# A change to a kernel

A Trainium2 kernel in Tile. Each change is traced through the code before it is run; then its result is given, and at the end why.

## The inputs

From the reference program:

~~~python
D_MODEL = 2048
BATCH = 1
SEQ = 256
DEPTH = 2
MEM_LEN = 256
HEAD_DIM = 128
MIX_W = D_MODEL
MEM_HEADS = 4
MEM_W = MEM_HEADS * HEAD_DIM
POOL_W = MIX_W - MEM_W
POOL_WINDOWS = (2, 4, 8, 16)
POOL_GROUPS = len(POOL_WINDOWS)
POOL_GC = POOL_W // POOL_GROUPS
NSA_W = MIX_W - MEM_W
NSA_HEADS = NSA_W // HEAD_DIM
NSA_KV_HEADS = 4
NSA_GROUP = NSA_HEADS // NSA_KV_HEADS
NSA_KV_W = NSA_KV_HEADS * HEAD_DIM
CMP_LEN = 32
CMP_STRIDE = 16
CMP_HID = 256
SEL_LEN = 64
SEL_TOPK = 16
WINDOW = 512
Q_CHUNK = 32
ROT_DIM = HEAD_DIM // 4
ROPE_THETA = 500000.0
NORM_EPS = 1e-6
FORCE_SCORE = 1e4
NEG_INF = -1e30
kernel_name = "yoco_pool_nsa_memory_hybrid"
_drawn_inputs = setup_inputs
def setup_inputs(seed: int = 0) -> dict:
    key = jax.random.key(seed)
    ks = jax.random.split(key, 20)
    n_a = DEPTH // 2
    n_b = DEPTH - n_a
    f32 = jnp.float32
    def w(k, shape, fan_in):
        return jax.random.normal(k, shape, f32) * (fan_in ** -0.5)
    def gain(k, shape):
        return 1.0 + 0.05 * jax.random.normal(k, shape, f32)
    x = jax.random.normal(ks[0], (BATCH, SEQ, D_MODEL), f32)
    mem = jax.random.normal(ks[1], (BATCH, MEM_LEN, D_MODEL), f32)
    offs = jax.random.randint(ks[2], (BATCH, 1), 0, 1024, dtype=jnp.int32)
    positions = (offs + jnp.arange(SEQ, dtype=jnp.int32)[None, :]).astype(jnp.int32)
    b_in_w = 2 * NSA_W + 3 * NSA_HEADS + 2 * MEM_W
    return {
        "x": x,
        "mem": mem,
        "positions": positions,
        "norm_g": gain(ks[3], (DEPTH, D_MODEL)),
        "mem_norm_g": gain(ks[4], (DEPTH, D_MODEL)),
        "w_mem_kv": w(ks[5], (DEPTH, D_MODEL, 2 * MEM_W), D_MODEL),
        "w_out": w(ks[6], (DEPTH, MIX_W, D_MODEL), MIX_W),
        "a_w_in": w(ks[7], (n_a, D_MODEL, 2 * POOL_W + 2 * MEM_W), D_MODEL),
        "a_w_pool": w(ks[8], (n_a, POOL_GROUPS, POOL_GC, POOL_GC), POOL_GC),
        "a_pool_scale": gain(ks[9], (n_a, POOL_W)),
        "b_w_in": w(ks[10], (n_b, D_MODEL, b_in_w), D_MODEL),
        "kv_norm_g": gain(ks[11], (D_MODEL,)),
        "w_kv": w(ks[12], (D_MODEL, 6 * NSA_KV_W), D_MODEL),
        "cmp_pe": 0.1 * jax.random.normal(ks[13], (2, CMP_LEN, HEAD_DIM), f32),
        "cmp_w1": w(ks[14], (2, CMP_LEN * HEAD_DIM, CMP_HID), CMP_LEN * HEAD_DIM),
        "cmp_w2": w(ks[15], (2, CMP_HID, HEAD_DIM), CMP_HID),
        "final_g": gain(ks[16], (D_MODEL,)),
    }
def setup_inputs(seed=0):
    import zlib
    import numpy as np
    out = dict(_drawn_inputs(seed))
    spreads = {}
    factors = {'mem_norm_g': 8.0, 'kv_norm_g': 8.0, 'cmp_pe': 4.576}
    for name, (base, spread) in spreads.items():
        noise = np.random.default_rng([zlib.crc32(name.encode()), seed]).standard_normal(out[name].shape)
        drawn = base * np.exp(spread * noise) if base else spread * noise
        out[name] = __import__('jax').numpy.asarray(drawn.astype(out[name].dtype))
    for name, factor in factors.items():
        out[name] = (out[name] * factor).astype(out[name].dtype)
    return out
~~~

## The kernel

This version passes the check below. Parts that the changes do not touch are left out, as marked.

~~~python
import math
from collections import deque
import numpy as np
import concourse.bass as bass
import concourse.tile as tile
from concourse import mybir
from concourse._compat import with_exitstack
F32 = mybir.dt.float32
F32R = mybir.dt.float32r
BF16 = mybir.dt.bfloat16
I32 = mybir.dt.int32
AF = mybir.ActivationFunctionType
ALU = mybir.AluOpType
AX = mybir.AxisListType
PSUM = bass.MemoryType.PSUM
DRAM = bass.MemoryType.DRAM
P = 128
S = 256
D = 2048
KT = D // P
HD = 128
SCALE = HD ** -0.5
EPS = 1e-6
NEG = -2.0 ** 100
POOL_WINDOWS = (2, 4, 8, 16)
NCMP = 15
MAGIC = 12582912.0
C_ID = 0
C_BT = C_ID + 128
BT_W = 144 + 128
C_M1 = C_BT + 4 * BT_W
C_MC = C_M1 + 256
C_RV = C_MC + 32
C_INV = C_RV + 2
C_N = C_INV + 16
def const_array():
    c = np.zeros((P, C_N), np.float32)
    c[:, C_ID:C_ID + 128] = np.eye(P, dtype=np.float32)
    t = np.arange(S)
    for gi, win in enumerate(POOL_WINDOWS):
        s_ = np.arange(S)[:, None]
        b = ((s_ <= t) & (s_ > t - win)) / np.minimum(t + 1, win) - (s_ == t)
        o = C_BT + gi * BT_W
        c[:, o:o + 144] = b[:128, :144]
        c[:, o + 144:o + BT_W] = b[128:, 128:]
    p = np.arange(P)[:, None]
    c[:, C_M1:C_M1 + 256] = np.where(np.arange(256)[None, :] <= p + 128, 0.0, NEG)
    n = np.arange(16)[None, :]
    for a in range(2):
        ok = (n < NCMP) & (16 * n + 31 <= p + 128 * a)
        c[:, C_MC + 16 * a:C_MC + 16 * a + 16] = np.where(ok, 0.0, NEG)
        c[:, C_RV + a] = (p[:, 0] + 128 * a) >= 31
    c[:, C_INV:C_INV + 16] = (500000.0 ** (-np.arange(16, dtype=np.float64) * 2.0 / 32)).astype(np.float32)[None, :]
    return c
@with_exitstack
def tile_trunk(ctx, tc, x, mem, positions, norm_g, mem_norm_g, w_mem_kv, w_out, a_w_in, a_w_pool,
               a_pool_scale, b_w_in, kv_norm_g, w_kv, cmp_pe, cmp_w1, cmp_w2, final_g, consts, out):
    nc = tc.nc
    V, A, G, T = nc.vector, nc.scalar, nc.gpsimd, nc.tensor
    def pool(name, bufs, **kw):
        return ctx.enter_context(tc.tile_pool(name=name, bufs=bufs, **kw))
    cp = pool("cp", 1)
    big = pool("big", 2)
    wr = pool("wr", 4)
    wsp = pool("wsp", 3)
    kvp = pool("kvp", 1)
    wk = pool("wk", 2)
    sm = pool("sm", 4)
    pj = pool("pj", 4, space=PSUM)
# ... lines 70 to 72 left out
    def f32(ap):
        return ap.bitcast(F32)
    bg = deque()
    def pump():
        moved, i = False, 0
        while i < len(bg):
            gen, beside = bg[i]
            if i and not beside:
                break
            try:
                next(gen)
                moved, i = True, i + 1
            except StopIteration:
                del bg[i]
        return moved
    def flush(upto=None):
        while bg and (upto is None or any(g is upto for g, _ in bg)):
            pump()
    def later(gen, beside=False):
        bg.append((gen, beside))
        return gen
    def natural():
        return wk.tile([P, 2, 512], F32, name="nat", tag="nat", bufs=3)
    def pst(name):
        return ms.tile([P, 512], F32, name=name, tag="ms")
    def qpair():
        return [wk.tile([P, S], F32R, name=f"q{i}", tag="q", bufs=8) for i in range(2)]
    def split_scaled(hi, lo, src, scale):
        A.activation(hi, src, AF.Copy, scale=scale)
        V.scalar_tensor_tensor(lo, src, scale, f32(hi), op0=ALU.mult, op1=ALU.subtract)
    def split(hi, lo, src, eng=None):
        A.copy(hi, src)
        (eng or V).tensor_tensor(out=lo, in0=src, in1=f32(hi), op=ALU.subtract)
    def mm3(o, s, m, start, stop, **kw):
        T.matmul(o, s[0], m[1], start=start, stop=False, **kw)
        T.matmul(o, s[0], m[0], start=False, stop=False, **kw)
        T.matmul(o, s[1], m[0], start=False, stop=stop, **kw)
    def wload(src, gain=None, dst=None):
        a, n = src.shape[1], src.shape[2]
        raw = wr.tile([P, 1024], F32, name="raw")[:, 0:a * n].rearrange("p (a n) -> p a n", n=n)
        nc.sync.dma_start(raw, src)
        wh, wl = dst or [wsp.tile([P, 1024], F32R, name=z)[:, 0:a * n].rearrange("p (a n) -> p a n", n=n)
# ... lines 115 to 121 left out
    def project(w, c0, nw, xs, gain=None, groups=None, pp=None, done=True, pre=None):
        wv = w.rearrange("(kt p) n -> p kt n", p=P)
        fresh = pp is None
        if fresh:
            pp = [pj.tile([P, 512], F32, name=f"pp{s}", tag="pp")[:, 0:nw] for s in range(2)]
        groups = list(range(KT // 2)) if groups is None else groups
        for i, kg in enumerate(groups):
            if pre:
                pre(kg)
            wt = wload(wv[:, 2 * kg:2 * kg + 2, c0:c0 + nw], gain[:, 2 * kg:2 * kg + 2] if gain is not None else None)
            for a in range(2):
                k = 2 * kg + a
                first = fresh and i == 0 and a == 0
                last = done and i == len(groups) - 1 and a == 1
                for s in range(2):
                    r = slice(s * P, (s + 1) * P)
                    mm3(pp[s], [z[:, r] for z in xs[k]], [z[:, a, :] for z in wt], first, last)
            pump()
        return pp
    def rstd_of(ss, name):
        n = ss.shape[1]
        v = cp.tile([P, n], F32, name=name + "_v")
        V.reduce_sum(v, ss, axis=AX.X)
        V.tensor_scalar(v, v, 1.0 / D, EPS, op0=ALU.mult, op1=ALU.add)
        r = cp.tile([P, n], F32, name=name)
        G.tensor_tensor(out=r, in0=v, in1=mhalf.to_broadcast([P, n]), op=ALU.pow)
        return r
    def big_pair(name):
        h = big.tile([P, KT, S], F32R, name=name + "h", tag="bigh")
        l = big.tile([P, KT, S], F32R, name=name + "l", tag="bigl")
        return [(h[:, k, :], l[:, k, :]) for k in range(KT)]
    def square_sum(src, acc):
        jk = wk.tile([P, 512], BF16, name="sqj", tag="sqj", bufs=1)[:, 0:src.shape[1]]
        A.activation(jk, src, AF.Square, accum_out=acc)
    def two_T(nat, k0, dst, gain=None):
        ps = pst("psT").rearrange("p (a s) -> p a s", s=S)
        n = len(dst)
        for a in range(n):
            for t in range(2):
                T.transpose(ps[:, a, t * P:(t + 1) * P], nat[:, t, (k0 + a) * P:(k0 + a + 1) * P], ident)
        for a in range(n):
            if gain is None:
                split(*dst[a], ps[:, a, :])
            else:
                split_scaled(*dst[a], ps[:, a, :], gain[:, a:a + 1])
    def rows_scaled(pp, r, nw):
        nat = natural()
        for t in range(2):
            A.activation(nat[:, t, 0:nw], pp[t][:, 0:nw], AF.Copy, scale=r[:, t:t + 1])
        return nat
    def silu_gate(pp, r, nw):
        gn = natural()
        for t in range(2):
            A.activation(gn[:, t, 0:nw], pp[t], AF.Silu, scale=r[:, t:t + 1])
        return gn
    def values(pp, r, vv):
        for t in range(2):
            split_scaled(vv[0][:, t, :], vv[1][:, t, :], pp[t], r[:, t:t + 1])
    def keys_T(nat, hi, lo):
        for h0 in (0, 2):
            ps = pst("psH").rearrange("p (a s) -> p a s", s=S)
            for a in range(2):
                for t in range(2):
                    T.transpose(ps[:, a, t * P:(t + 1) * P], nat[:, t, (h0 + a) * P:(h0 + a + 1) * P], ident)
            split(hi[:, h0:h0 + 2, :], lo[:, h0:h0 + 2, :], ps)
            yield
    def q_T(nat, h):
        ps = pst("psQ")[:, 0:S]
        for t in range(2):
            T.transpose(ps[:, t * P:(t + 1) * P], nat[:, t, h * P:(h + 1) * P], ident)
        q = qpair()
        split(q[0], q[1], ps)
        return q
    def gate_T(gn, h):
        ps = pst("psG")[:, 0:S]
        for t in range(2):
            T.transpose(ps[:, t * P:(t + 1) * P], gn[:, t, h * P:(h + 1) * P], ident)
        gt = wk.tile([P, S], F32, name="gt", tag="gt", bufs=5)
        A.copy(gt, ps)
        return gt
    def gated_out(o, gt, yh, yl):
        y = wk.tile([P, S], F32, name="yf", tag="yf", bufs=2)
        V.tensor_tensor(out=y, in0=o, in1=gt, op=ALU.mult)
        split(yh, yl, y, G)
    def mem_attention(qn, gn, kT, vv, ys):
        qs, gt = [], []
        for h in range(4):
            qs.append(q_T(qn, h))
            if h % 2:
                yield
        pms = {}
        def scores(h):
            sc = pst("scm").rearrange("p (t m) -> p t m", m=S)
            for t in range(2):
                r = slice(t * P, (t + 1) * P)
                mm3(sc[:, t, :], [z[:, r] for z in qs[h]], [z[:, h, :] for z in kT], True, True)
            mx = sm.tile([P, 2], F32, name="mmx")
            V.reduce_max(mx, sc, axis=AX.X)
            V.tensor_scalar(mx, mx, -SCALE, None, op0=ALU.mult)
            pm = wk.tile([P, 800], F32, name="pm", tag="pm", bufs=2)[:, 0:512].rearrange("p (t m) -> p t m", m=S)
            su = sm.tile([P, 2], F32, name="msu")
            for t in range(2):
                A.activation(pm[:, t, :], sc[:, t, :], AF.Exp, bias=mx[:, t:t + 1], scale=SCALE,
                             accum_out=su[:, t:t + 1])
            V.reciprocal(su, su)
            for t in range(2):
                V.tensor_scalar(pm[:, t, :], pm[:, t, :], su[:, t:t + 1], None, op0=ALU.mult)
            pms[h] = pm
        def transposed(h):
            ps = pst("ptm").rearrange("p (a s) -> p a s", s=S)
            for m in range(2):
                for t in range(2):
                    T.transpose(ps[:, m, t * P:(t + 1) * P], pms[h][:, t, m * P:(m + 1) * P], ident)
            pt = [wk.tile([P, 2, S], F32R, name=f"pA{i}", tag=f"pA{i}") for i in range(2)]
            split(*pt, ps)
            pms[h] = pt
        def outs(h):
            o = ot.tile([P, 512], F32, name="o_m", tag="ot")[:, 0:S]
            for m in range(2):
                mm3(o, [z[:, m, h * HD:(h + 1) * HD] for z in vv], [z[:, m, :] for z in pms[h]], m == 0, m == 1)
            gated_out(o, gt[h], *ys[h])
        scores(0)
        gt.append(gate_T(gn, 0))
        yield
        scores(1)
        gt.append(gate_T(gn, 1))
        yield
        gt.append(gate_T(gn, 2))
        gt.append(gate_T(gn, 3))
        yield
        for h in range(4):
            transposed(h)
            yield
            outs(h)
            if h + 2 < 4:
                scores(h + 2)
            yield
    cst = cp.tile([P, C_N], F32, name="cst")
    ident = cst[:, C_ID:C_ID + 128]
    nc.scalar.dma_start(ident, consts[:, C_ID:C_ID + 128])
    rows = wk.tile([92, 128], F32, name="rows", tag="pm", bufs=2)
    nc.scalar.dma_start(rows[0:32, :], mem_norm_g.rearrange("l (k p) -> (l k) p", p=P))
    nc.scalar.dma_start(rows[32:64, :], norm_g.rearrange("l (k p) -> (l k) p", p=P))
    nc.scalar.dma_start(rows[64:80, :], kv_norm_g.rearrange("(k p) -> k p", p=P))
    nc.scalar.dma_start(rows[80:92, :], a_pool_scale.rearrange("o (k p) -> (o k) p", p=P))
    perow = wk.tile([64, 128], F32, name="perow", tag="pm", bufs=2)
    nc.scalar.dma_start(perow, cmp_pe.rearrange("a l d -> (a l) d"))
    mask1 = cst[:, C_M1:C_M1 + 256]
    mask0 = cst[:, C_M1 + 128:C_M1 + 256]
    invf = cst[:, C_INV:C_INV + 16]
    mhalf = cp.tile([P, 1], F32, name="mhalf")
    G.memset(mhalf, -0.5)
    posi = cp.tile([P, 3], I32, name="posi")
    G.memset(posi, 0)
    wz = wk.tile([P, 512], BF16, name="wz", tag="sqj", bufs=1)
    V.memset(wz, 0.0)
    wo = ot.tile([P, 512], F32, name="wo", tag="ot")
    for i in range(7):
        T.matmul(wo, wz[:, 0:128], wz, start=i == 0, stop=i == 6)
    cols = cp.tile([P, 160], F32, name="cols")
    tp = pst("tp_cols")
    T.transpose(tp[:, 0:92], rows, ident[:92, :92])
    T.transpose(tp[:, 92:156], perow, ident[:64, :64])
    V.tensor_copy(cols[:, 0:156], tp[:, 0:156])
    memg = [cols[:, 0:16], cols[:, 16:32]]
    ng = [cols[:, 32:48], cols[:, 48:64]]
    kvg = cols[:, 64:80]
    psc = cols[:, 80:92]
    pecol = [cols[:, 92:124], cols[:, 124:156]]
    trig = cp.tile([P, 3, 2, 32], F32, name="trig")
    def rotary_tables():
        nc.gpsimd.dma_start(cst[:, 128:], consts[:, 128:])
        nc.gpsimd.dma_start(posi[:, 0:2], positions.rearrange("o (t p) -> p (o t)", p=P))
        for g in range(4):
            nc.gpsimd.dma_start(posi[16 * g:16 * g + NCMP, 2:3],
                                positions[0, 31:31 + 16 * NCMP - 15:16].rearrange("(n o) -> n o", o=1))
        yield
        yield
        posf = cp.tile([P, 3], F32, name="posf")
        V.tensor_copy(posf, posi)
        ang = wk.tile([P, 48], F32, name="ang", tag="rp1", bufs=1)
        kk = wk.tile([P, 48], F32, name="kk", tag="rp2", bufs=1)
        for a in range(3):
            V.tensor_scalar(ang[:, 16 * a:16 * a + 16], invf, posf[:, a:a + 1], None, op0=ALU.mult)
        V.tensor_scalar(kk, ang, 1.0 / (2 * math.pi), MAGIC, op0=ALU.mult, op1=ALU.add)
        V.tensor_scalar(kk, kk, -MAGIC, None, op0=ALU.add)
        yield
        rem = 2 * math.pi
        for bits in (5, 14, 22, None):
            piece = rem if bits is None else math.floor(rem * 2 ** bits) / 2 ** bits
            rem -= piece
            V.scalar_tensor_tensor(ang, kk, -piece, ang, op0=ALU.mult, op1=ALU.add)
        V.tensor_scalar(ang, ang, 3.1415925, -3.1415925, op0=ALU.min, op1=ALU.max)
        yield
        angv = ang.rearrange("p (a j) -> p a j", j=16)
        sn = cp.tile([P, 3, 16], F32, name="sn")
        A.activation(sn, angv, AF.Sin)
        hs = cp.tile([P, 3, 16], F32, name="hs")
        A.activation(hs, angv, AF.Sin, scale=0.5)
        V.tensor_tensor(out=hs, in0=hs, in1=hs, op=ALU.mult)
        V.tensor_scalar(trig[:, :, 0, 0:16], hs, -2.0, 1.0, op0=ALU.mult, op1=ALU.add)
        V.tensor_scalar(trig[:, :, 0, 16:32], hs, -2.0, 1.0, op0=ALU.mult, op1=ALU.add)
        V.tensor_scalar(trig[:, :, 1, 0:16], sn, -1.0, None, op0=ALU.mult)
        V.tensor_copy(trig[:, :, 1, 16:32], sn)
        yield
    def rope(v, h, a0, na, np_=P):
        cb = trig[:np_, a0:a0 + na, 0, :].unsqueeze(2).to_broadcast([np_, na, h, 32])
        sl = trig[:np_, a0:a0 + na, 1, 0:16].unsqueeze(2).to_broadcast([np_, na, h, 16])
        sh = trig[:np_, a0:a0 + na, 1, 16:32].unsqueeze(2).to_broadcast([np_, na, h, 16])
        t1 = wk.tile([P, 2, 4, 32], F32, name="rp1", tag="rp1", bufs=1)[:np_, 0:na, 0:h, :]
        t2 = wk.tile([P, 2, 4, 32], F32, name="rp2", tag="rp2", bufs=1)[:np_, 0:na, 0:h, :]
        V.tensor_tensor(out=t1, in0=v[:, :, :, 0:32], in1=cb, op=ALU.mult)
        V.tensor_tensor(out=t2[:, :, :, 0:16], in0=v[:, :, :, 16:32], in1=sl, op=ALU.mult)
        V.tensor_tensor(out=t2[:, :, :, 16:32], in0=v[:, :, :, 0:16], in1=sh, op=ALU.mult)
        V.tensor_tensor(out=v[:, :, :, 0:32], in0=t1, in1=t2, op=ALU.add)
    def heads(nat, n):
        return nat[:, :, 0:n * HD].rearrange("p t (h d) -> p t h d", d=HD)
    memT = big_pair("mt")
    mn = [kvp.tile([P, 2, 2, 512], F32, name=f"mn{i}", tag=("bk", "bv")[i]) for i in range(2)]
    mv = mem[0].rearrange("(t p) d -> p t d", p=P)
    mss = cp.tile([P, 2, 4], F32, name="mss")
    def mem_chunk(c):
        return mn[c // 2][:, c % 2]
    def pre_mem(kg):
        c = kg // 2
        if kg % 2 == 0:
            nc.sync.dma_start(mem_chunk(c), mv[:, :, c * 512:(c + 1) * 512])
        two_T(mem_chunk(c), 2 * (kg % 2), memT[2 * kg:2 * kg + 2])
    def mem_squares():
        yield
        yield
        yield
        for c in range(4):
            for t in range(2):
                square_sum(mem_chunk(c)[:, t, :], mss[:, t, c:c + 1])
            yield
    sq = later(mem_squares())
    kT0 = kvp.tile([P, 2, 4, S], F32R, name="ak", tag="ak")
    v0 = kvp.tile([P, 2, 2, 512], F32R, name="av", tag="av")
    kT0, v0 = [kT0[:, i] for i in range(2)], [v0[:, i] for i in range(2)]
    pp = project(w_mem_kv[0], 0, 512, memT, memg[0], pre=pre_mem)
    flush(sq)
    rm = rstd_of(mss, "rm")
    later(keys_T(rows_scaled(pp, rm, 512), *kT0))
    x0 = big_pair("x0")
    xv = x[0].rearrange("(t p) d -> p t d", p=P)
    xss = cp.tile([P, 2, 4], F32, name="xss")
    def x_transposes():
        for c in range(4):
            xn = natural()
            nc.sync.dma_start(xn, xv[:, :, c * 512:(c + 1) * 512])
            yield
            for j in range(2):
                k = 4 * c + 2 * j
                square_sum(xn[:, j, :], xss[:, j, c:c + 1])
                two_T(xn, 2 * j, x0[k:k + 2], ng[0][:, k:k + 2])
                yield
    later(rotary_tables())
    xt = later(x_transposes())
    pp = project(w_mem_kv[0], 512, 512, memT, memg[0])
    values(pp, rm, v0)
    kT1 = kvp.tile([P, 2, 4, S], F32R, name="bk", tag="bk")
    v1 = kvp.tile([P, 2, 2, 512], F32R, name="bv", tag="bv")
    kT1, v1 = [kT1[:, i] for i in range(2)], [v1[:, i] for i in range(2)]
    pp = project(w_mem_kv[1], 0, 512, memT, memg[1])
    later(keys_T(rows_scaled(pp, rm, 512), *kT1))
    pp = project(w_mem_kv[1], 512, 512, memT, memg[1])
    values(pp, rm, v1)
    flush()
    rx = rstd_of(xss, "rx")
    y0 = big_pair("y0")
    qn = rows_scaled(project(a_w_in[0], 3072, 512, x0), rx, 512)
    gn = silu_gate(project(a_w_in[0], 3584, 512, x0), rx, 512)
    later(mem_attention(qn, gn, kT0, v0, y0[12:]))
    def pooled(g, un, ds_, wps):
        bt = cst[:, C_BT + g * BT_W:C_BT + (g + 1) * BT_W]
        wpv = a_w_pool[0, g].rearrange("(a p) n -> p a n", p=P)
        for c in range(3):
            pool_, tags = (kvp, ("vc0", "vc1")) if c == 2 else (wk, ("pB0", "pB1"))
            dst = [pool_.tile([P, 512], F32R, name=f"wp{i}", tag=tags[i])[:, 0:384]
# ... lines 402 to 432 left out
    h1d = dr.tile([S, D], F32, name="h1d")
    h1v = h1d.rearrange("(t p) d -> p t d", p=P)
    ov = out[0].rearrange("(t p) d -> p t d", p=P)
    h1 = big_pair("h1")
    ss1 = cp.tile([P, 2, 4], F32, name="ss1")
    def h1_T(xr, c):
        yield
        for j in range(2):
            k = 4 * c + 2 * j
            two_T(xr, 2 * j, h1[k:k + 2])
            yield
# ... lines 444 to 458 left out
    bw = b_w_in[0]
    pp = project(bw, 3108, 512, h1, ng[1], groups=[0, 1, 2, 3, 4, 5], done=False)
    flush()
    pp = project(bw, 3108, 512, h1, ng[1], groups=[6, 7], pp=pp)
    r1 = rstd_of(ss1, "r1")
    nr1 = cp.tile([P, 2], F32, name="nr1")
    V.tensor_scalar(nr1, r1, -1.0, None, op0=ALU.mult)
    y1 = big_pair("y1")
    qn = rows_scaled(pp, r1, 512)
    gn = silu_gate(project(bw, 3620, 512, h1, ng[1]), r1, 512)
    later(mem_attention(qn, gn, kT1, v1, y1[12:]))
    kc = [kvp.tile([P, 4, 16], F32R, name=f"kc{i}") for i in range(2)]
    vs = kvp.tile([P, 2, 2, 512], F32R, name="vs", tag="ak")
    vw = kvp.tile([P, 2, 2, 512], F32R, name="vw", tag="av")
    vs, vw = [vs[:, i] for i in range(2)], [vw[:, i] for i in range(2)]
    vc = [kvp.tile([P, 4, HD], F32R, name=f"vc{i}", tag=f"vc{i}") for i in range(2)]
    def compress(idx, nat):
        zs = [kvp.tile([P, 32, 4, 16], F32R, name=f"z{i}", tag=("bk", "bv")[i]) for i in range(2)]
        pe = pecol[idx]
        for g in range(4):
            z = wk.tile([P, 800], F32, name="z", tag="pm", bufs=2)[:, 0:512].rearrange("p (l n) -> p l n", n=16)
            ps = pst("psC")[:, 0:S]
            for t in range(2):
                T.transpose(ps[:, t * P:(t + 1) * P], nat[:, t, g * P:(g + 1) * P], ident)
            G.memset(z[:, 16:32, 15:16], 0.0)
            pv = ps.rearrange("p (n l) -> p l n", l=16)
            V.tensor_tensor(out=z[:, 0:16, :], in0=pv, in1=pe[:, 0:16].unsqueeze(2).to_broadcast([P, 16, 16]), op=ALU.add)
            V.tensor_tensor(out=z[:, 16:32, 0:15], in0=pv[:, :, 1:16],
                            in1=pe[:, 16:32].unsqueeze(2).to_broadcast([P, 16, 15]), op=ALU.add)
            split(zs[0][:, :, g, :], zs[1][:, :, g, :], z)
            yield
        yield
        w1 = cmp_w1[idx].rearrange("(l p) n -> p l n", p=P)
        hp = ot.tile([P, 512], F32, name="hp", tag="ot")[0:64, 0:256]
        for lg in range(8):
            wt = wload(w1[:, 4 * lg:4 * lg + 4, :])
            for a in range(4):
                l = 4 * lg + a
                mm3(hp, [z[:, l, :, :] for z in zs], [z[:, a, :] for z in wt], l == 0, l == 31)
            yield
        hn = wk.tile([64, 256], F32, name="hn", tag="pm", bufs=2)
        A.activation(hn, hp, AF.Silu)
        yield
        ps = pst("hT")[:, 0:128].rearrange("p (a n) -> p a n", n=64)
        for a in range(2):
            T.transpose(ps[:, a, :], hn[:, a * P:(a + 1) * P], ident[:64, :64])
        hh = [wk.tile([P, 2, 64], F32R, name=f"hh{i}", tag=f"hh{i}", bufs=1) for i in range(2)]
        split(*hh, ps)
        w2 = wload(cmp_w2[idx].rearrange("(a p) n -> p a n", p=P))
        yield
        if idx == 0:
            o = ot.tile([P, 512], F32, name="kco", tag="ot")[0:64, 0:128]
            for a in range(2):
                mm3(o, [z[:, a, :] for z in hh], [z[:, a, :] for z in w2], a == 0, a == 1)
            kn = wk.tile([64, 128], F32, name="kn", tag="pm", bufs=2)
            V.tensor_copy(kn, o)
            rope(kn.unsqueeze(1).unsqueeze(1), 1, 2, 1, 64)
            yield
            yield
            ps = pst("kcT")[:, 0:64]
            T.transpose(ps, kn, ident[:64, :64])
            split(*kc, ps.rearrange("p (g n) -> p g n", n=16))
        else:
            o = ot.tile([P, 512], F32, name="vco", tag="ot")[0:16, :].rearrange("p (g d) -> p g d", d=HD)
            for g in range(4):
                n_ = slice(16 * g, 16 * g + 16)
                for a in range(2):
                    mm3(o[:, g, :], [z[:, a, n_] for z in hh], [z[:, a, :] for z in w2], a == 0, a == 1)
            split(vc[0][0:16], vc[1][0:16], o)
        yield
    kcn = rows_scaled(project(w_kv, 0, 512, h1, kvg), r1, 512)
    pp = project(w_kv, 512, 512, h1, kvg)
    flush()
    later(compress(0, kcn))
    vcn = rows_scaled(pp, r1, 512)
    values(project(w_kv, 1536, 512, h1, kvg), r1, vs)
    later(compress(1, vcn))
    values(project(w_kv, 2560, 512, h1, kvg), r1, vw)
    ksn = rows_scaled(project(w_kv, 1024, 512, h1, kvg), r1, 512)
    rope(heads(ksn, 4), 4, 0, 2)
    flush()
    kn = [kvp.tile([P, 4, 512], F32R, name=f"kn{i}", tag=("bk", "bv")[i]) for i in range(2)]
    later(keys_T(ksn, *[z[:, :, 0:256] for z in kn]))
    kwn = rows_scaled(project(w_kv, 2048, 512, h1, kvg), r1, 512)
    rope(heads(kwn, 4), 4, 0, 2)
    later(keys_T(kwn, *[z[:, :, 256:512] for z in kn]))
    gates = cp.tile([P, 2, 36], F32, name="gates")
    def nsa_group(g, qn, gref):
        qs, gt, pms = [], [], {}
        kcg = [z[:, g, :] for z in kc]
        def scores(h):
            q0, q1 = [z[:, 0:P] for z in qs[h]], [z[:, P:S] for z in qs[h]]
            pm = wk.tile([P, 800], F32, name="pm", tag="pm", bufs=2)
            s0 = pst("sc0")
            k0 = [z[:, g, :].rearrange("p (a m) -> p a m", m=256)[:, :, 0:128] for z in kn]
            mm3(s0[:, 0:256].rearrange("p (a m) -> p a m", m=128), q0, k0, True, True)
            mm3(s0[:, 256:272], q0, kcg, True, True)
            mm3(s0[:, 272:288], q1, kcg, True, True)
            s1 = pst("sc1")
            mm3(s1, q1, [z[:, g, :] for z in kn], True, True)
            mx = sm.tile([P, 2, 3], F32, name="nmx")
            su = sm.tile([P, 2, 3], F32, name="nsu")
            segs = [(s0[:, 0:128], 512, 128, mask0, 0, 1), (s0[:, 128:256], 640, 128, mask0, 0, 2),
                    (s0[:, 256:272], 768, 16, cst[:, C_MC:C_MC + 16], 0, 0),
                    (s0[:, 272:288], 784, 16, cst[:, C_MC + 16:C_MC + 32], 1, 0),
                    (s1[:, 0:256], 0, 256, mask1, 1, 1), (s1[:, 256:512], 256, 256, mask1, 1, 2)]
            for src, o, n, mk, t, b in segs:
                V.tensor_tensor_reduce(pm[:, o:o + n], src, mk, 1.0, -3.0e38, ALU.add, ALU.max, mx[:, t, b:b + 1])
            V.tensor_scalar(mx, mx, -SCALE, None, op0=ALU.mult)
            for src, o, n, mk, t, b in segs:
                A.activation(pm[:, o:o + n], pm[:, o:o + n], AF.Exp, bias=mx[:, t, b:b + 1], scale=SCALE,
                             accum_out=su[:, t, b:b + 1])
            cf = sm.tile([P, 2, 3], F32, name="ncf")
            V.reciprocal(cf, su)
            hd = 3 * g + h
            V.tensor_tensor(out=cf, in0=cf, in1=gates[:, :, 3 * hd:3 * hd + 3], op=ALU.mult)
            for src, o, n, mk, t, b in segs:
                V.tensor_scalar(pm[:, o:o + n], pm[:, o:o + n], cf[:, t, b:b + 1], None, op0=ALU.mult)
            pms[h] = pm
        def transposed(h):
            pm = pms[h]
            pa = pst("ptA").rearrange("p (a s) -> p a s", s=S)
            for a in range(2):
                T.transpose(pa[:, a, 0:P], pm[:, 512 + 128 * a:640 + 128 * a], ident)
                T.transpose(pa[:, a, P:S], pm[:, 256 * a:256 * a + 128], ident)
            pA = [wk.tile([P, 2, S], F32R, name=f"pA{i}", tag=f"pA{i}") for i in range(2)]
            split(*pA, pa)
            pb = pst("ptB")
            for a in range(2):
                T.transpose(pb[:, a * P:(a + 1) * P], pm[:, 256 * a + 128:256 * a + 256], ident)
                T.transpose(pb[0:16, 256 + a * P:256 + (a + 1) * P], pm[:, 768 + 16 * a:784 + 16 * a], ident)
            pB = [wk.tile([P, 512], F32R, name=f"pB{i}", tag=f"pB{i}") for i in range(2)]
            split(*[z[:, 0:256] for z in pB], pb[:, 0:256])
            split(*[z[0:16, 256:512] for z in pB], pb[0:16, 256:512])
            pms[h] = pA, pB
        def outs(h):
            pA, pB = pms[h]
            hd = 3 * g + h
            o = ot.tile([P, 512], F32, name="o_n", tag="ot")[:, 0:S]
            d_ = slice(g * HD, (g + 1) * HD)
            kw = dict(skip_group_check=True)
            mm3(o, [z[:, 0, d_] for z in vs], [z[:, 0, :] for z in pA], True, False, **kw)
            mm3(o, [z[:, 0, d_] for z in vw], [z[:, 1, :] for z in pA], False, False, **kw)
            mm3(o[:, P:S], [z[:, 1, d_] for z in vs], [z[:, 0:128] for z in pB], False, False, **kw)
            mm3(o[:, P:S], [z[:, 1, d_] for z in vw], [z[:, 128:256] for z in pB], False, False, **kw)
            mm3(o, [z[0:16, g, :] for z in vc], [z[0:16, 256:512] for z in pB], False, True, **kw)
            gated_out(o, gt[h], *y1[hd])
        def steps(n):
            for _ in range(n):
                yield
        qs += [q_T(qn, 0), q_T(qn, 1)]
        yield
        qs.append(q_T(qn, 2))
        yield
        scores(0)
        yield from steps(4)
        scores(1)
        yield from steps(3)
        while not gref:
            yield
        transposed(0)
        gt.append(gate_T(gref[0], 0))
        yield
        gt += [gate_T(gref[0], 1), gate_T(gref[0], 2)]
        yield
        outs(0)
        scores(2)
        yield from steps(2)
# ... lines 627 to 631 left out
        yield from steps(2)
        outs(2)
        yield
    groups_ = []
    for g in (3, 0, 1, 2):
        pq = project(bw, 384 * g, 420 if g == 3 else 384, h1, ng[1])
        if g == 3:
            for t in range(2):
                A.activation(gates[:, t, :], pq[t][:, 384:420], AF.Exp, scale=nr1[:, t:t + 1])
            V.tensor_scalar(gates, gates, 1.0, None, op0=ALU.add)
            V.reciprocal(gates, gates)
            for t in range(2):
                gc = gates[:, t, :].rearrange("p (h b) -> p h b", b=3)[:, :, 0]
                V.tensor_scalar(gc, gc, cst[:, C_RV + t:C_RV + t + 1], None, op0=ALU.mult)
        qn = rows_scaled(pq, r1, 384)
        rope(heads(qn, 3), 3, 0, 2)
        gref = []
        groups_.append(later(nsa_group(g, qn, gref), True))
        gref.append(silu_gate(project(bw, 1572 + 384 * g, 384, h1, ng[1]), r1, 384))
    fgv = final_g.rearrange("(o n) -> o n", o=1)
    ss2 = cp.tile([P, 2, 8], F32, name="ss2")
    V.memset(ss2, 0.0)
    hg = [kvp.tile([P, D], F32, name=f"hg{t}", tag=("ak", "av")[t]) for t in range(2)]
    early, rest = [6, 7, 5, 0, 1, 2], [4, 3]
    def residual(n_):
        xr = natural()
        nc.sync.dma_start(xr[:, :, 0:n_.stop - n_.start], h1v[:, :, n_])
        fgb = wk.tile([P, 512], F32, name="fgb", tag="pm", bufs=2)[:, 0:n_.stop - n_.start]
        nc.sync.dma_start(fgb, fgv[:, n_].to_broadcast([P, n_.stop - n_.start]))
        return xr, fgb
    def finish(pp_, xr, fgb, n_, t, part):
        w_ = n_.stop - n_.start
        V.tensor_tensor(out=xr[:, t, 0:w_], in0=pp_, in1=xr[:, t, 0:w_], op=ALU.add)
        square_sum(xr[:, t, 0:w_], ss2[:, t, part:part + 1])
        V.tensor_tensor(out=hg[t][:, n_], in0=xr[:, t, 0:w_], in1=fgb, op=ALU.mult)
    def store(t):
        r2 = rstd_of(ss2[:, t:t + 1, :], f"r2_{t}")
        for i, (o, n) in enumerate(((0, 512), (1280, 384), (512, 768), (1664, 384))):
            z = hg[t][:, o:o + n]
            if i % 2:
                A.activation(z, z, AF.Copy, scale=r2)
            else:
                V.tensor_scalar(z, z, r2, None, op0=ALU.mult)
            (nc.scalar if i % 2 else nc.sync).dma_start(ov[:, t, o:o + n], z)
    cn = [slice(512 * c, 512 * c + 512) for c in range(3)] + [slice(1536, 1792), slice(1792, 2048)]
    flush(groups_[2])
    p0 = project(w_out[1], 0, 512, y1, groups=early, done=False)
    p1 = project(w_out[1], 512, 512, y1, groups=early, done=False)
    flush()
    p0 = project(w_out[1], 0, 512, y1, groups=rest, pp=p0)
    z0 = residual(cn[0])
    for t in range(2):
        finish(p0[t], *z0, cn[0], t, 0)
    p1 = project(w_out[1], 512, 512, y1, groups=rest, pp=p1)
    z1 = residual(cn[1])
    for t in range(2):
        finish(p1[t], *z1, cn[1], t, 1)
    lw = [big.tile([P, KT, 256], F32R, name=f"lw{i}", tag=("bigh", "bigl")[i]) for i in range(2)]
    wv = w_out[1].rearrange("(kt p) n -> p kt n", p=P)
    def last_weights():
        for kq in range(4):
            k_ = slice(4 * kq, 4 * kq + 4)
            wload(wv[:, k_, cn[4]], dst=[z[:, k_, :] for z in lw])
            yield
            yield
# ... lines 697 to 707 left out
    for t in range(2):
        p4 = pj.tile([P, 512], F32, name="p4", tag="pp")[:, 0:256]
        r = slice(t * P, (t + 1) * P)
        for k in range(KT):
            mm3(p4, [z[:, r] for z in y1[k]], [z[:, k, :] for z in lw], k == 0, k == KT - 1)
        finish(p4, *z4, cn[4], t, 4)
        store(t)
_INS = ['x', 'mem', 'positions', 'norm_g', 'mem_norm_g', 'w_mem_kv', 'w_out', 'a_w_in', 'a_w_pool',
        'a_pool_scale', 'b_w_in', 'kv_norm_g', 'w_kv', 'cmp_pe', 'cmp_w1', 'cmp_w2', 'final_g']
_OUTS = [((1, 256, 2048), 'float32')]
def kernel(**inputs):
    import concourse.bacc as _bacc
    from concourse.bass_utils import run_bass_kernel_spmd as _run
    nc = _bacc.Bacc("TRN2", target_bir_lowering=False, num_devices=1)
    arrays, args = {}, []
    arrs = [(n, np.ascontiguousarray(inputs[n])) for n in _INS] + [("consts", const_array())]
    for name, a in arrs:
        arrays[f"in_{name}_dram"] = a
        args.append(nc.dram_tensor(f"in_{name}_dram", a.shape, mybir.dt.from_np(a.dtype), kind="ExternalInput").ap())
    for i, (shape, dtype) in enumerate(_OUTS):
        dt = mybir.dt.from_np(np.dtype(dtype))
        args.append(nc.dram_tensor(f"out_{i}_dram", shape, dt, kind="ExternalOutput").ap())
    with tile.TileContext(nc) as tc:
        tile_trunk(tc, *args)
    r = _run(nc, [arrays], core_ids=[0])
    got = tuple(r.results[0][f"out_{i}_dram"] for i in range(len(_OUTS)))
    return got[0]
~~~

## The check

Each version is built for the chip and then run in the instruction-level simulator with its race detector on. The run must end, and the outputs must be finite and agree with the reference within bounds. A version can fail by a data race, a semaphore race, a deadlock, NaN or inf, wrong values, a read of memory that it has not written, or a refusal by the build. The simulator fills memory that was never written with NaN and refuses most reads of bytes that still belong to an earlier tile. Tile gives a tile its slot at its first write; tiles of one tag take their slots in the order in which the code first writes them, while other ready work may be reordered; a deadlock over slots is found when the kernel is built. The race detector takes semaphore waits and drains, with what follows from them, as order. Queue order serves between TensorE's matmuls and transposes, except in the row-tile case below; on another engine it does not order a compute instruction's write after an earlier compute instruction's read, whatever the distance. It also counts as data races, when nothing orders them, two engines on one PSUM bank and 32-partition quadrant, reads included; two matmuls from different row tiles of one tiling mode into one bank and quadrant; and two Pool instructions in which different Q7 cores both read or both write the same 16 partitions, the cores being counted from each operand's start partition. A wait on an engine's compute instruction covers its earlier compute instructions. Most reads of SBUF or PSUM bytes last written under another tensor's name are refused, padding included.

## Change 1, to the kernel above

~~~diff
--- before.py
+++ after.py
@@ -25,8 +25,7 @@
 POOL_WINDOWS = (2, 4, 8, 16)
 NCMP = 15
 MAGIC = 12582912.0
-C_ID = 0
-C_BT = C_ID + 128
+C_BT = 0
 BT_W = 144 + 128
 C_M1 = C_BT + 4 * BT_W
 C_MC = C_M1 + 256
@@ -35,7 +34,6 @@
 C_N = C_INV + 16
 def const_array():
     c = np.zeros((P, C_N), np.float32)
-    c[:, C_ID:C_ID + 128] = np.eye(P, dtype=np.float32)
     t = np.arange(S)
     for gi, win in enumerate(POOL_WINDOWS):
         s_ = np.arange(S)[:, None]
@@ -52,9 +50,12 @@
         c[:, C_RV + a] = (p[:, 0] + 128 * a) >= 31
     c[:, C_INV:C_INV + 16] = (500000.0 ** (-np.arange(16, dtype=np.float64) * 2.0 / 32)).astype(np.float32)[None, :]
     return c
+def first_array(inputs):
+    rows = [np.asarray(inputs[n]).reshape(-1, P) for n in ("mem_norm_g", "norm_g", "kv_norm_g", "a_pool_scale", "cmp_pe")]
+    return np.ascontiguousarray(np.concatenate([np.eye(P, dtype=np.float32)] + [r.T for r in rows], axis=1))
 @with_exitstack
-def tile_trunk(ctx, tc, x, mem, positions, norm_g, mem_norm_g, w_mem_kv, w_out, a_w_in, a_w_pool,
-               a_pool_scale, b_w_in, kv_norm_g, w_kv, cmp_pe, cmp_w1, cmp_w2, final_g, consts, out):
+def tile_trunk(ctx, tc, x, mem, positions, w_mem_kv, w_out, a_w_in, a_w_pool, b_w_in, w_kv, cmp_w1, cmp_w2,
+               final_g, first, consts, out):
     nc = tc.nc
     V, A, G, T = nc.vector, nc.scalar, nc.gpsimd, nc.tensor
     def pool(name, bufs, **kw):
@@ -183,7 +184,7 @@
             for a in range(2):
                 for t in range(2):
                     T.transpose(ps[:, a, t * P:(t + 1) * P], nat[:, t, (h0 + a) * P:(h0 + a + 1) * P], ident)
-            split(hi[:, h0:h0 + 2, :], lo[:, h0:h0 + 2, :], ps)
+            split(hi[:, h0:h0 + 2], lo[:, h0:h0 + 2], ps.rearrange("p a (t m) -> p a t m", m=P))
             yield
     def q_T(nat, h):
         ps = pst("psQ")[:, 0:S]
@@ -256,16 +257,15 @@
             if h + 2 < 4:
                 scores(h + 2)
             yield
+    fst = cp.tile([P, 128 + 156], F32, name="fst")
+    nc.sync.dma_start(fst, first)
+    ident, cols = fst[:, 0:128], fst[:, 128:]
+    memg = [cols[:, 0:16], cols[:, 16:32]]
+    ng = [cols[:, 32:48], cols[:, 48:64]]
+    kvg = cols[:, 64:80]
+    psc = cols[:, 80:92]
+    pecol = [cols[:, 92:124], cols[:, 124:156]]
     cst = cp.tile([P, C_N], F32, name="cst")
-    ident = cst[:, C_ID:C_ID + 128]
-    nc.scalar.dma_start(ident, consts[:, C_ID:C_ID + 128])
-    rows = wk.tile([92, 128], F32, name="rows", tag="pm", bufs=2)
-    nc.scalar.dma_start(rows[0:32, :], mem_norm_g.rearrange("l (k p) -> (l k) p", p=P))
-    nc.scalar.dma_start(rows[32:64, :], norm_g.rearrange("l (k p) -> (l k) p", p=P))
-    nc.scalar.dma_start(rows[64:80, :], kv_norm_g.rearrange("(k p) -> k p", p=P))
-    nc.scalar.dma_start(rows[80:92, :], a_pool_scale.rearrange("o (k p) -> (o k) p", p=P))
-    perow = wk.tile([64, 128], F32, name="perow", tag="pm", bufs=2)
-    nc.scalar.dma_start(perow, cmp_pe.rearrange("a l d -> (a l) d"))
     mask1 = cst[:, C_M1:C_M1 + 256]
     mask0 = cst[:, C_M1 + 128:C_M1 + 256]
     invf = cst[:, C_INV:C_INV + 16]
@@ -276,21 +276,11 @@
     wz = wk.tile([P, 512], BF16, name="wz", tag="sqj", bufs=1)
     V.memset(wz, 0.0)
     wo = ot.tile([P, 512], F32, name="wo", tag="ot")
-    for i in range(7):
-        T.matmul(wo, wz[:, 0:128], wz, start=i == 0, stop=i == 6)
-    cols = cp.tile([P, 160], F32, name="cols")
-    tp = pst("tp_cols")
-    T.transpose(tp[:, 0:92], rows, ident[:92, :92])
-    T.transpose(tp[:, 92:156], perow, ident[:64, :64])
-    V.tensor_copy(cols[:, 0:156], tp[:, 0:156])
-    memg = [cols[:, 0:16], cols[:, 16:32]]
-    ng = [cols[:, 32:48], cols[:, 48:64]]
-    kvg = cols[:, 64:80]
-    psc = cols[:, 80:92]
-    pecol = [cols[:, 92:124], cols[:, 124:156]]
+    for i in range(12):
+        T.matmul(wo, wz[:, 0:128], wz, start=i == 0, stop=i == 11)
     trig = cp.tile([P, 3, 2, 32], F32, name="trig")
     def rotary_tables():
-        nc.gpsimd.dma_start(cst[:, 128:], consts[:, 128:])
+        nc.sync.dma_start(cst, consts)
         nc.gpsimd.dma_start(posi[:, 0:2], positions.rearrange("o (t p) -> p (o t)", p=P))
         for g in range(4):
             nc.gpsimd.dma_start(posi[16 * g:16 * g + NCMP, 2:3],
@@ -337,24 +327,22 @@
     def heads(nat, n):
         return nat[:, :, 0:n * HD].rearrange("p t (h d) -> p t h d", d=HD)
     memT = big_pair("mt")
-    mn = [kvp.tile([P, 2, 2, 512], F32, name=f"mn{i}", tag=("bk", "bv")[i]) for i in range(2)]
+    mn = [kvp.tile([P, 4, 2, 256], F32, name=f"mn{i}", tag=("bk", "bv")[i]) for i in range(2)]
     mv = mem[0].rearrange("(t p) d -> p t d", p=P)
-    mss = cp.tile([P, 2, 4], F32, name="mss")
+    mss = cp.tile([P, 2, 8], F32, name="mss")
     def mem_chunk(c):
-        return mn[c // 2][:, c % 2]
+        return mn[c // 4][:, c % 4]
     def pre_mem(kg):
-        c = kg // 2
-        if kg % 2 == 0:
-            nc.sync.dma_start(mem_chunk(c), mv[:, :, c * 512:(c + 1) * 512])
-        two_T(mem_chunk(c), 2 * (kg % 2), memT[2 * kg:2 * kg + 2])
+        nc.sync.dma_start(mem_chunk(kg), mv[:, :, kg * 256:(kg + 1) * 256])
+        two_T(mem_chunk(kg), 0, memT[2 * kg:2 * kg + 2])
     def mem_squares():
-        yield
-        yield
-        yield
-        for c in range(4):
+        for _ in range(4):
+            yield
+        for c in range(8):
             for t in range(2):
                 square_sum(mem_chunk(c)[:, t, :], mss[:, t, c:c + 1])
-            yield
+            if c % 2:
+                yield
     sq = later(mem_squares())
     kT0 = kvp.tile([P, 2, 4, S], F32R, name="ak", tag="ak")
     v0 = kvp.tile([P, 2, 2, 512], F32R, name="av", tag="av")
@@ -362,7 +350,7 @@
     pp = project(w_mem_kv[0], 0, 512, memT, memg[0], pre=pre_mem)
     flush(sq)
     rm = rstd_of(mss, "rm")
-    later(keys_T(rows_scaled(pp, rm, 512), *kT0))
+    later(keys_T(rows_scaled(pp, rm, 512), *[z.rearrange("p h (t m) -> p h t m", m=P) for z in kT0]))
     x0 = big_pair("x0")
     xv = x[0].rearrange("(t p) d -> p t d", p=P)
     xss = cp.tile([P, 2, 4], F32, name="xss")
@@ -384,7 +372,7 @@
     v1 = kvp.tile([P, 2, 2, 512], F32R, name="bv", tag="bv")
     kT1, v1 = [kT1[:, i] for i in range(2)], [v1[:, i] for i in range(2)]
     pp = project(w_mem_kv[1], 0, 512, memT, memg[1])
-    later(keys_T(rows_scaled(pp, rm, 512), *kT1))
+    later(keys_T(rows_scaled(pp, rm, 512), *[z.rearrange("p h (t m) -> p h t m", m=P) for z in kT1]))
     pp = project(w_mem_kv[1], 512, 512, memT, memg[1])
     values(pp, rm, v1)
     flush()
@@ -467,7 +455,7 @@
     qn = rows_scaled(pp, r1, 512)
     gn = silu_gate(project(bw, 3620, 512, h1, ng[1]), r1, 512)
     later(mem_attention(qn, gn, kT1, v1, y1[12:]))
-    kc = [kvp.tile([P, 4, 16], F32R, name=f"kc{i}") for i in range(2)]
+    kcn = kvp.tile([64, 128], F32, name="kcn")
     vs = kvp.tile([P, 2, 2, 512], F32R, name="vs", tag="ak")
     vw = kvp.tile([P, 2, 2, 512], F32R, name="vw", tag="av")
     vs, vw = [vs[:, i] for i in range(2)], [vw[:, i] for i in range(2)]
@@ -510,14 +498,8 @@
             o = ot.tile([P, 512], F32, name="kco", tag="ot")[0:64, 0:128]
             for a in range(2):
                 mm3(o, [z[:, a, :] for z in hh], [z[:, a, :] for z in w2], a == 0, a == 1)
-            kn = wk.tile([64, 128], F32, name="kn", tag="pm", bufs=2)
-            V.tensor_copy(kn, o)
-            rope(kn.unsqueeze(1).unsqueeze(1), 1, 2, 1, 64)
-            yield
-            yield
-            ps = pst("kcT")[:, 0:64]
-            T.transpose(ps, kn, ident[:64, :64])
-            split(*kc, ps.rearrange("p (g n) -> p g n", n=16))
+            V.tensor_copy(kcn, o)
+            rope(kcn.unsqueeze(1).unsqueeze(1), 1, 2, 1, 64)
         else:
             o = ot.tile([P, 512], F32, name="vco", tag="ot")[0:16, :].rearrange("p (g d) -> p g d", d=HD)
             for g in range(4):
@@ -526,10 +508,10 @@
                     mm3(o[:, g, :], [z[:, a, n_] for z in hh], [z[:, a, :] for z in w2], a == 0, a == 1)
             split(vc[0][0:16], vc[1][0:16], o)
         yield
-    kcn = rows_scaled(project(w_kv, 0, 512, h1, kvg), r1, 512)
+    kcr = rows_scaled(project(w_kv, 0, 512, h1, kvg), r1, 512)
     pp = project(w_kv, 512, 512, h1, kvg)
     flush()
-    later(compress(0, kcn))
+    later(compress(0, kcr))
     vcn = rows_scaled(pp, r1, 512)
     values(project(w_kv, 1536, 512, h1, kvg), r1, vs)
     later(compress(1, vcn))
@@ -537,56 +519,69 @@
     ksn = rows_scaled(project(w_kv, 1024, 512, h1, kvg), r1, 512)
     rope(heads(ksn, 4), 4, 0, 2)
     flush()
-    kn = [kvp.tile([P, 4, 512], F32R, name=f"kn{i}", tag=("bk", "bv")[i]) for i in range(2)]
-    later(keys_T(ksn, *[z[:, :, 0:256] for z in kn]))
+    kn = [kvp.tile([P, 4, 528], F32R, name=f"kn{i}", tag=("bk", "bv")[i]) for i in range(2)]
+    def cmp_keys():
+        ps = pst("kcT")[:, 0:64]
+        T.transpose(ps, kcn, ident[:64, :64])
+        split(*[z[:, :, 0:16] for z in kn], ps.rearrange("p (g n) -> p g n", n=16))
+        yield
+    def keys_of(off):
+        return [z[:, :, 16:528].rearrange("p g (t b m) -> p g t b m", b=2, m=128)[:, :, :, off, :] for z in kn]
+    later(cmp_keys())
+    later(keys_T(ksn, *keys_of(0)))
     kwn = rows_scaled(project(w_kv, 2048, 512, h1, kvg), r1, 512)
     rope(heads(kwn, 4), 4, 0, 2)
-    later(keys_T(kwn, *[z[:, :, 256:512] for z in kn]))
+    later(keys_T(kwn, *keys_of(1)))
     gates = cp.tile([P, 2, 36], F32, name="gates")
     def nsa_group(g, qn, gref):
         qs, gt, pms = [], [], {}
-        kcg = [z[:, g, :] for z in kc]
         def scores(h):
             q0, q1 = [z[:, 0:P] for z in qs[h]], [z[:, P:S] for z in qs[h]]
             pm = wk.tile([P, 800], F32, name="pm", tag="pm", bufs=2)
-            s0 = pst("sc0")
-            k0 = [z[:, g, :].rearrange("p (a m) -> p a m", m=256)[:, :, 0:128] for z in kn]
-            mm3(s0[:, 0:256].rearrange("p (a m) -> p a m", m=128), q0, k0, True, True)
-            mm3(s0[:, 256:272], q0, kcg, True, True)
-            mm3(s0[:, 272:288], q1, kcg, True, True)
-            s1 = pst("sc1")
-            mm3(s1, q1, [z[:, g, :] for z in kn], True, True)
+            s0, s1 = pst("sc0"), pst("sc1")
+            mm3(s0[:, 0:272], q0, [z[:, g, 0:272] for z in kn], True, True)
+            mm3(s0[:, 272:400], q1, [z[:, g, 400:528] for z in kn], True, True)
+            mm3(s1[:, 0:400], q1, [z[:, g, 0:400] for z in kn], True, True)
             mx = sm.tile([P, 2, 3], F32, name="nmx")
             su = sm.tile([P, 2, 3], F32, name="nsu")
-            segs = [(s0[:, 0:128], 512, 128, mask0, 0, 1), (s0[:, 128:256], 640, 128, mask0, 0, 2),
-                    (s0[:, 256:272], 768, 16, cst[:, C_MC:C_MC + 16], 0, 0),
-                    (s0[:, 272:288], 784, 16, cst[:, C_MC + 16:C_MC + 32], 1, 0),
-                    (s1[:, 0:256], 0, 256, mask1, 1, 1), (s1[:, 256:512], 256, 256, mask1, 1, 2)]
-            for src, o, n, mk, t, b in segs:
-                V.tensor_tensor_reduce(pm[:, o:o + n], src, mk, 1.0, -3.0e38, ALU.add, ALU.max, mx[:, t, b:b + 1])
+            half = sm.tile([P, 1], F32, name="half")
+            low = -3.0e38
+            def masked(o, n, src, mk, start, acc):
+                dst = pm[:, o:o + n]
+                if len(src.shape) == 3:
+                    dst, mk = [z.rearrange("p (a m) -> p a m", m=128) for z in (dst, mk)]
+                V.tensor_tensor_reduce(dst, src, mk, 1.0, start, ALU.add, ALU.max, acc)
+            masked(0, 16, s0[:, 0:16], cst[:, C_MC:C_MC + 16], low, mx[:, 0, 0:1])
+            masked(16, 128, s0[:, 16:144], mask0, low, mx[:, 0, 1:2])
+            masked(144, 128, s0[:, 144:272], mask0, low, mx[:, 0, 2:3])
+            masked(656, 128, s0[:, 272:400], mask0, low, half)
+            masked(272, 16, s1[:, 0:16], cst[:, C_MC + 16:C_MC + 32], low, mx[:, 1, 0:1])
+            masked(288, 256, s1[:, 16:400].rearrange("p (a m) -> p a m", m=128)[:, ::2, :], mask1, low, mx[:, 1, 1:2])
+            masked(544, 128, s1[:, 144:272], mask1[:, 0:128], half, mx[:, 1, 2:3])
+            segs = [(0, 16, 0, 0), (16, 128, 0, 1), (144, 128, 0, 2), (272, 16, 1, 0), (288, 256, 1, 1), (544, 256, 1, 2)]
             V.tensor_scalar(mx, mx, -SCALE, None, op0=ALU.mult)
-            for src, o, n, mk, t, b in segs:
+            for o, n, t, b in segs:
                 A.activation(pm[:, o:o + n], pm[:, o:o + n], AF.Exp, bias=mx[:, t, b:b + 1], scale=SCALE,
                              accum_out=su[:, t, b:b + 1])
             cf = sm.tile([P, 2, 3], F32, name="ncf")
             V.reciprocal(cf, su)
             hd = 3 * g + h
             V.tensor_tensor(out=cf, in0=cf, in1=gates[:, :, 3 * hd:3 * hd + 3], op=ALU.mult)
-            for src, o, n, mk, t, b in segs:
+            for o, n, t, b in segs:
                 V.tensor_scalar(pm[:, o:o + n], pm[:, o:o + n], cf[:, t, b:b + 1], None, op0=ALU.mult)
             pms[h] = pm
         def transposed(h):
             pm = pms[h]
             pa = pst("ptA").rearrange("p (a s) -> p a s", s=S)
             for a in range(2):
-                T.transpose(pa[:, a, 0:P], pm[:, 512 + 128 * a:640 + 128 * a], ident)
-                T.transpose(pa[:, a, P:S], pm[:, 256 * a:256 * a + 128], ident)
+                T.transpose(pa[:, a, 0:P], pm[:, 16 + 128 * a:144 + 128 * a], ident)
+                T.transpose(pa[:, a, P:S], pm[:, 288 + 256 * a:416 + 256 * a], ident)
             pA = [wk.tile([P, 2, S], F32R, name=f"pA{i}", tag=f"pA{i}") for i in range(2)]
             split(*pA, pa)
             pb = pst("ptB")
             for a in range(2):
-                T.transpose(pb[:, a * P:(a + 1) * P], pm[:, 256 * a + 128:256 * a + 256], ident)
-                T.transpose(pb[0:16, 256 + a * P:256 + (a + 1) * P], pm[:, 768 + 16 * a:784 + 16 * a], ident)
+                T.transpose(pb[:, a * P:(a + 1) * P], pm[:, 416 + 256 * a:544 + 256 * a], ident)
+                T.transpose(pb[0:16, 256 + a * P:256 + (a + 1) * P], pm[:, 272 * a:272 * a + 16], ident)
             pB = [wk.tile([P, 512], F32R, name=f"pB{i}", tag=f"pB{i}") for i in range(2)]
             split(*[z[:, 0:256] for z in pB], pb[:, 0:256])
             split(*[z[0:16, 256:512] for z in pB], pb[0:16, 256:512])
@@ -614,13 +609,14 @@
         yield from steps(4)
         scores(1)
         yield from steps(3)
+        transposed(0)
+        yield
         while not gref:
             yield
-        transposed(0)
+        yield
         gt.append(gate_T(gref[0], 0))
         yield
         gt += [gate_T(gref[0], 1), gate_T(gref[0], 2)]
-        yield
         outs(0)
         scores(2)
         yield from steps(2)
@@ -632,8 +628,8 @@
         yield from steps(2)
         outs(2)
         yield
-    groups_ = []
-    for g in (3, 0, 1, 2):
+    nsa = {}
+    def project_q(g):
         pq = project(bw, 384 * g, 420 if g == 3 else 384, h1, ng[1])
         if g == 3:
             for t in range(2):
@@ -646,8 +642,17 @@
         qn = rows_scaled(pq, r1, 384)
         rope(heads(qn, 3), 3, 0, 2)
         gref = []
-        groups_.append(later(nsa_group(g, qn, gref), True))
-        gref.append(silu_gate(project(bw, 1572 + 384 * g, 384, h1, ng[1]), r1, 384))
+        nsa[g] = later(nsa_group(g, qn, gref), True), gref
+    def project_gate(g):
+        nsa[g][1].append(silu_gate(project(bw, 1572 + 384 * g, 384, h1, ng[1]), r1, 384))
+    project_q(3)
+    project_q(0)
+    project_gate(3)
+    project_q(1)
+    project_gate(0)
+    project_q(2)
+    project_gate(1)
+    project_gate(2)
     fgv = final_g.rearrange("(o n) -> o n", o=1)
     ss2 = cp.tile([P, 2, 8], F32, name="ss2")
     V.memset(ss2, 0.0)
@@ -674,7 +679,7 @@
                 V.tensor_scalar(z, z, r2, None, op0=ALU.mult)
             (nc.scalar if i % 2 else nc.sync).dma_start(ov[:, t, o:o + n], z)
     cn = [slice(512 * c, 512 * c + 512) for c in range(3)] + [slice(1536, 1792), slice(1792, 2048)]
-    flush(groups_[2])
+    flush(nsa[1][0])
     p0 = project(w_out[1], 0, 512, y1, groups=early, done=False)
     p1 = project(w_out[1], 512, 512, y1, groups=early, done=False)
     flush()
@@ -712,15 +717,16 @@
             mm3(p4, [z[:, r] for z in y1[k]], [z[:, k, :] for z in lw], k == 0, k == KT - 1)
         finish(p4, *z4, cn[4], t, 4)
         store(t)
-_INS = ['x', 'mem', 'positions', 'norm_g', 'mem_norm_g', 'w_mem_kv', 'w_out', 'a_w_in', 'a_w_pool',
-        'a_pool_scale', 'b_w_in', 'kv_norm_g', 'w_kv', 'cmp_pe', 'cmp_w1', 'cmp_w2', 'final_g']
+_INS = ['x', 'mem', 'positions', 'w_mem_kv', 'w_out', 'a_w_in', 'a_w_pool', 'b_w_in', 'w_kv', 'cmp_w1', 'cmp_w2',
+        'final_g']
 _OUTS = [((1, 256, 2048), 'float32')]
 def kernel(**inputs):
     import concourse.bacc as _bacc
     from concourse.bass_utils import run_bass_kernel_spmd as _run
     nc = _bacc.Bacc("TRN2", target_bir_lowering=False, num_devices=1)
     arrays, args = {}, []
-    arrs = [(n, np.ascontiguousarray(inputs[n])) for n in _INS] + [("consts", const_array())]
+    arrs = [(n, np.ascontiguousarray(inputs[n])) for n in _INS]
+    arrs += [("first", first_array(inputs)), ("consts", const_array())]
     for name, a in arrs:
         arrays[f"in_{name}_dram"] = a
         args.append(nc.dram_tensor(f"in_{name}_dram", a.shape, mybir.dt.from_np(a.dtype), kind="ExternalInput").ap())
~~~

### Trace

1. Hunks in order.
- `C_ID` and the `np.eye` line leave `consts`; `C_BT = 0`.
- `first_array` and the signature: new DRAM input `first`, [128, 284].
- `keys_T`: 4-D destinations and a rearranged `ps`.
- `fst` replaces the `rows`, `perow`, `tp_cols` and `cols` tiles; warm-up grows from 7 to 12 matmuls; `cst` is loaded whole on `nc.sync`.
- `mn` becomes [P,4,2,256], `mss` [P,2,8]; one DMA per `kg`; `mem_squares` is re-paced.
- `kT0`/`kT1` are passed as 4-D views.
- `kc` is replaced by `kcn` [64,128]; the transpose moves to `cmp_keys`; `kn` becomes [P,4,528]; `keys_of` is new.
- `scores`: new `s0`/`s1` layout, `half`, `masked`, `segs`; `transposed` gets new offsets.
- `nsa_group` yields move; projections are reordered (tags `nat`, `q`, `pm`, `pA`, `pB`, `gt`).
- `flush(nsa[1][0])`; `_INS`.

2. `fst`. The rows give 32+32+16+12+64 = 156 columns in the old order of `cols`. One DMA writes all 284 columns before any read. The fp32-to-fp32 `cst` load needs no cast, so `nc.sync` is legal; it is traced in `rotary_tables`, and the `flush()` before `rx` precedes every printed reader outside it. The removed transposes fed only `cols`.

3. Is a `mem` chunk squared before its DMA? `project` pumps once per `kg`, after `pre(kg)`. Pumps 1-4 meet the bare yields. Pump 5 (kg=4, chunks 0-4 loaded) squares 0,1; pump 6 squares 2,3; pump 7 (kg=6) squares 4,5; pump 8 (kg=7) squares 6,7, both loaded. All eight columns of `mss` are written, and `flush(sq)` closes it.

4. `kn` layout per group: columns 0:16 compressed, 16:144 sel t0, 144:272 win t0, 272:400 sel t1, 400:528 win t1. `keys_of` gives [p,g,t,m], matching `ps` as [p,a,t,m]. `kcn` is written in `compress(0)`, finished by the `flush()` before `kn`. The later name `kcr` keeps `kcn` from being rebound. Growth is 256 bytes per partition per tag.

5. `scores` matmuls. `s0[0:272]` is q0 against cmp, sel0, win0; `s0[272:400]` is q1 against win1; `s1[0:400]` is q1 against cmp, sel0, win0, sel1. Each fits a bank. The second group's start clears bits, not data, and the first group has already ended.

6. The `masked` writes into `pm`: 0:16, 16:144, 144:272, 656:784, 272:288, 288:544, 544:672. The strided `[:, ::2, :]` picks sel0 and sel1, matching `mask1`.

7. Does the last segment `(544, 256, 1, 2)` have its bytes? It spans 544:800 and should hold win0 at 544:672 and win1 at 672:800. `transposed` agrees: a=1 reads `pm[:, 544:672]` for `pA` and `pm[:, 672:800]` for `pB`. But win1 is written by `masked(656, 128, s0[:, 272:400], mask0, low, half)`, which covers 656:784. The later `masked(544, 128, ...)` overwrites 656:672. Nothing writes 784:800. In the passing code the offsets tiled 0:800 exactly (512, 640, 768, 784, 0, 256); here 16 columns are missing and win1 is shifted by 16.

8. First reader: `A.activation(pm[:, o:o + n], pm[:, o:o + n], AF.Exp, ...)` with o=544, n=256, in the first `scores(0)` of group 3. It reads 784:800 of a fresh `pm` tile. Nothing writes them through this tile, so these bytes were not written under it on any schedule; earlier tiles of tag `pm` wrote at most 512 columns (`[:, 0:512]` in `mem_attention` and `compress`, `hn` 256). The check lists a read of unwritten memory as a failure; NaN in `su` and the output would only follow from it. Whether the run gets that far depends on the build, which finds slot deadlocks first.

9. Does the new order close a slot cycle? Pumps are numbered from `project_q(3)` as 1-8; those finish `keys_T(kwn)`. `nsa_group(3)` is appended after pump 8.
- `project_q(0)`, pumps 9-16: group 3 makes q tiles 0,1 (pump 9) and 2 (10), then `scores(0)` at 11 writes `pm` A. Four yields cover 11-14; `scores(1)` at 15 writes `pm` B, with yields at 15, 16, 17.
- `nsa_group(0)` is appended after 16 with beside=True.
- `project_gate(3)`, pumps 17-24. Pump 17: group 3 takes its third yield; group 0 does two `q_T`. Pump 18: group 3 runs `transposed(0)`, reading A and writing `pA`/`pB` tile 1; group 0 does its third `q_T`. Pump 19: group 3 spins on `gref`; group 0 `scores(0)` writes `pm` C, taking A's slot, already free.
- Pump 23: group 0 `scores(1)` writes `pm` D. Tag `pm` has `bufs=2`; B and C are live.

10. Who frees B or C? B is read by group 3 `transposed(1)`, in the left-out lines 627-631, after `outs(0)` and `scores(2)`; those lines are not visible. C is read by group 0 `transposed(0)` at pump 26, which is printed. It needs `ms` tiles `ptA`, `ptB` and `pA`/`pB` tile 2, second of two slots, so C can be released without D if `ms` allows.

11. Tag `ms`: `scores(1)` at pump 23 writes `sc0`, `sc1`, held until the `masked` lines write D, and D waits for C or B. `ptA` at pump 26 comes later in tag `ms`; between them lies only one other `pst` tile, `psG` (gref arrives after 24; group 3 yields at 25, then `gate_T` writes `psG` at 26, which frees itself through `gt`). The `ms` pool's depth is in the left-out lines 70-72. `pj` takes 4 of 8 banks and `ot` at least one, leaving `ms` 2 or 3. With 2 the cycle closes here; with 3, `psG`, `ptA` and `ptB` rotate through the spare slot and C is freed, so D proceeds.

12. Next trip, assuming 3. Pump 27: group 3 runs `outs(0)`, then `scores(2)` writes `pm` E; B and D are live. B's reader `transposed(1)` is not printed before `scores(2)`, and the printed lines hold only `transposed(0)` there, so it follows. It needs `pA` tile 3, freed by `outs(0)` just issued, and one spare `ms` slot beside E's two held ones. D's `sc0`/`sc1` are released once C is freed. So B can be released and E proceeds. Group 0 `transposed(1)` and the steps after it up to `outs(2)` are left out; `pA` tile 2 is held until group 0 `outs(0)`, traced after `gate(0)` at 33-40, which needs only `pj`, `nat` and the weight tiles of `wload`.

13. Tag `nat`, 3 slots: qn3, qn0, gn3, qn1, gn0, qn2, gn1, gn2. qn tiles are released after three `q_T`, which need tag `q` (8 slots, 6 per group). Group 0's tiles 9-12 need group 3's first four released: `scores(0)` and `scores(1)` of group 3, both done. Group 1's tiles 13-18 need group 3 `scores(2)` (E), group 0 `scores(0)` and D. These resolve as in steps 11-12. gn0 needs only qn0's or qn1's release. No cycle is established by printed lines, though the margin is thin.

14. Remaining places. `half` is written before its use as the start value, and Tile orders the two. `flush(nsa[1][0])` waits for groups 3, 0 and 1 only if they end in order; `early` reads k-tiles 0-5 and 10-15, heads of groups 0, 1 and 3, which started no later than group 1, as before.

15. Weighing. A slot deadlock at build would come first, but it rests on the unseen `ms` depth and lines 627-631 and is only possible. The gap at `pm[:, 784:800]` is certain on every schedule and is met at the `Exp` of the last segment (o=544, n=256) in the first NSA `scores(0)`. The forecast is a read of memory that this tile never wrote, with NaN and deadlock as the lesser alternatives.

Verdict before the run: it reads memory that it has not written, or goes out of bounds (chance of passing: 2 in 100).

### Result

The version read memory that it had not written, or went out of bounds.

~~~text
RuntimeError: Attempt to read data for sbuf tensor pm_6019 (id: 985) accessed memory that's partially uninitialized
~~~

## Trying a fix

Step 7 found this fault and step 8 its reader: `pm_6019` is a `pm` tile whose columns 784:800 stay unwritten because `masked(656, ...)` ends at 784. The repair must supply 672:800; `segs` and `transposed` already agree on that range, so only this offset changes.

~~~diff
--- before.py
+++ after.py
@@ -555,5 +555,5 @@
             masked(16, 128, s0[:, 16:144], mask0, low, mx[:, 0, 1:2])
             masked(144, 128, s0[:, 144:272], mask0, low, mx[:, 0, 2:3])
-            masked(656, 128, s0[:, 272:400], mask0, low, half)
+            masked(672, 128, s0[:, 272:400], mask0, low, half)
             masked(272, 16, s1[:, 0:16], cst[:, C_MC + 16:C_MC + 32], low, mx[:, 1, 0:1])
             masked(288, 256, s1[:, 16:400].rearrange("p (a m) -> p a m", m=128)[:, ::2, :], mask1, low, mx[:, 1, 1:2])
~~~

The seven `masked` writes now tile 0:800 without overlap: 0, 16, 144, 272, 288, 544 and 672. The second window half no longer loses columns, and `half` still seeds the maximum over both. No tile or wait is added, and the failing version was already built and reached the simulator, so a slot deadlock is unlikely. A wrong value or race further on, hidden by the first stop, is the remaining risk. Chance of passing: 90 in 100.

The patched version passed the check.

The pass confirms the offset as the cause and bears out the forecast: no fault hidden behind the first stop appeared. The patched version was not run on a chip. The patch cures the fault, since `transposed` and the `Exp` now find the second window half where they look. It adds no order and gives up no overlap and no part of the change.

## Why change 1 failed

The rule comes from the code's offsets: a segment filled by two `masked` calls must have the second start at the first offset plus its length, here 544 + 128. Before the change one `segs` list gave the offset both to the masked write and to the `Exp`, so the two could not disagree. The change keeps `segs` for the readers and writes with separate offsets.

A chip would be harmed too, by the code's arithmetic (not run): 16 scores are lost, 112 stand 16 columns off against the `vw` rows, and 16 stale values enter `su` and the output.

The trace in hindsight. Step 7 decided it and holds, as does step 8's choice of reader. Step 14 was false in one detail: `early` reads k-tiles 0-5 and 10-15, but only 0-5, 10 and 11 are heads of groups 0, 1 and 3, while 12-15 are `y1[12:]`, written by `mem_attention`. The slot deadlock weighed in steps 9 to 13 is settled: the build ended, and the patched version keeps the same order of projections and yields, so it has no such cycle. Step 11 guessed the depth of `ms` from the bank count, step 12 assumed 3 slots and placed `transposed(1)` in left-out lines, and step 8's bound on earlier `pm` tiles covered the printed ones only.

To carry over. When a change re-lays the columns of a packed tile, list each write as an interval and check that the intervals cover every range the readers use, at the offsets the readers expect.
